# A change to a kernel

A Trainium2 kernel in raw Bass. Each change is traced through the code before it is run; then its result is given, and at the end why.

## The inputs

From the reference program:

~~~python
D_MODEL = 1024
BATCH = 1
SEQ = 512
DEPTH = 2
N_MEM = 256
N_MIXERS = 2
N_A = (DEPTH + 1) // 2
N_B = DEPTH // 2
MIX_WIDTH = D_MODEL
MEM_HEADS = 4
MEM_HEAD_DIM = MIX_WIDTH // 4 // MEM_HEADS
MEM_WIDTH = MEM_HEADS * MEM_HEAD_DIM
MIXER_WIDTH = MIX_WIDTH - MEM_WIDTH
GLA_HEADS = 4
GLA_DV = MIXER_WIDTH // GLA_HEADS
GLA_DK = GLA_DV // 2
GLA_HK = GLA_HEADS * GLA_DK
GLA_GATE_RANK = 16
GLA_GATE_TAU = 16.0
GLA_CHUNK = 64
GLA_IN = 2 * GLA_HK + MIXER_WIDTH + GLA_GATE_RANK + MEM_WIDTH + MIX_WIDTH
DIL_GROUPS = ((128, 1), (512, 4), (2048, 16))
DIL_HEADS = 6
DIL_HEAD_DIM = MIXER_WIDTH // DIL_HEADS
DIL_IN = len(DIL_GROUPS) * 3 * MIXER_WIDTH + MEM_WIDTH + MIX_WIDTH
ROPE_THETA = 500000.0
ROPE_DIM = DIL_HEAD_DIM // 4
NORM_EPS = 1e-6
GRID_W = 64
CTX_LEN = 256
MIX_WIDTH_2 = D_MODEL
NA_HEADS = 6
NA_HEAD_DIM = 64
NA_WIDTH = NA_HEADS * NA_HEAD_DIM
NA_WIN_H = 8
NA_WIN_W = 16
NA_QBLOCK = 16
NA_STRIP = NA_QBLOCK + NA_WIN_W
DIFF_HEADS = 4
DIFF_QK_DIM = 48
def setup_inputs(seed=0):
    out = dict(first_inputs(seed))
    for name, value in second_inputs(seed + 1).items():
        if name != "x":
            out[name + "_2"] = value
    return out
def setup_inputs(seed=0):
    import zlib
    import numpy as np
    out = dict(_drawn_inputs(seed))
    spreads = {}
    factors = {'mem_norm_w': 8.0,
     'norm_w': 2.84,
     'b_gate': 2.716,
     'gla_norm_w': 5.555,
     'na_rpb_2': 8.0,
     'diff_lk2_2': 8.0,
     'conv_b_2': 6.689,
     'conv_ln_b_2': 8.0}
    for name, (base, spread) in spreads.items():
        noise = np.random.default_rng([zlib.crc32(name.encode()), seed]).standard_normal(out[name].shape)
        drawn = base * np.exp(spread * noise) if base else spread * noise
        out[name] = __import__('jax').numpy.asarray(drawn.astype(out[name].dtype))
    for name, factor in factors.items():
        out[name] = (out[name] * factor).astype(out[name].dtype)
    return out
~~~

## The kernel

This version passes the check below. Parts that the changes do not touch are left out, as marked.

~~~python
from contextlib import ExitStack
import itertools
import math
import numpy as np
import concourse.bass as bass
from concourse import mybir
ALU = mybir.AluOpType
ACT = mybir.ActivationFunctionType
F32 = mybir.dt.float32
I32 = mybir.dt.int32
F32R = mybir.dt.float32r
AX_X = mybir.AxisListType.X
AX_XY = mybir.AxisListType.XY
P = 128
D = 1024
KT = D // P
T = 512
TT = T // P
NMEM = 256
CT = NMEM // P
# ... lines 21 to 23 left out
WCOLS = 512
WSLOTS = 3
# ... lines 26 to 32 left out
HT_BANKS = 5
DEPTH = 3
# ... lines 35 to 37 left out
GH, GK, GV = 4, 96, 192
GCHUNK = 64
GRANK = 16
GTAU = 16.0
BH, BD = 6, 128
BG = 3
DIL = 4
NH, ND = 6, 64
GRID_W, GRID_H = 64, 8
NQB = 4
STRIP = 32
DH, DD, DV = 4, 48, 96
DPAD = 64
# ... lines 51 to 57 left out
C_NK, C_NV, C_DK, C_DV, C_NQ, C_NG, C_DQ, C_DG, C_CA, C_CB, C_CG = (
    0, 384, 768, 1152, 1536, 1920, 2304, 2688, 3072, 3328, 3584)
# ... lines 60 to 66 stand in the diff
BIAS_KIND = (0, 1, 1, 2)
BIAS_OFF = (0, -8, -16)
RPB = NH * 15 * 31
# ... lines 70 to 100 left out
    for kind, block in enumerate((0, 1, 3)):
# ... lines 102 to 108 left out
def schedule():
    s = []
    add = lambda readers, *key: s.append((key, readers))
# ... lines 112 to 144 left out
    add("aa", "Ao", 2)
    add("vvvv", "AdS", 3)
# ... lines 147 to 157 stand in the diff
    add("", "wide", "wout", "A", 0, (2, 3))
    add("", "wlo", "wout", "A", 0, (2,))
    add("", "outs", "wout", "A", 0, (4, 5))
# ... lines 161 to 166 left out
    def modulation():
        n = next(chunk_no)
        if n:
            l, j = divmod(n - 1, MODS)
            add("v", "modC", l, j)
            if j == MODS - 1:
                add("", "modT", l)
        if n < 2 * MODS:
            add("v", "mod", *divmod(n, MODS))
# ... lines 176 to 184 stand in the diff
    add("av" * 4, "mT", "B")
    add("aav", "Bproj", 0, 2)
    add("vv", "mPV", "B")
    for h in range(BH):
# ... lines 189 to 191 left out
        if h + 1 < BH:
# ... lines 193 to 196 left out
            if h + 2 < BH:
                modulation()
# ... lines 199 to 209 stand in the diff
            modulation()
            add("avav", "BT", h)
            add("", "outs", "wout", "B", 0, (6, 7, 0, 1, 2, 3, 4))
# ... lines 213 to 218 left out
    for l in range(2):
        both = l == 0
        lat_ctx = "av" * both or "a"
        if both:
            add("vvv", "nkc", l)
        add("v" * 8, "hT", f"C{l}")
        add("aaa", "nk", l)
# ... lines 226 to 233 stand in the diff
        values = [("av", "dF", l, "v", g) for g in range(3)]
        for p in range(3):
            pair, before = (2 * p, 2 * p + 1), (2 * p - 2, 2 * p - 1)
# ... lines 237 to 253 left out
        def turn(slot):
            for n in (2 * slot - 2, 2 * slot - 1):
                if 0 <= n < len(turns):
                    add("a", "dX", l, *turns[n])
            for n in (2 * slot, 2 * slot + 1):
                if n < len(turns):
                    what, t = turns[n]
                    add("v" if t < TT else "a", "dP", l, what, t)
# ... lines 262 to 292 left out
    wide = [i for i, (key, _) in enumerate(s) if key in (("wout", "A"), ("wout", "B"), ("doT", 0, TT - 1))]
    bounds = [count(s[:i]) for i in wide] + [count(s)]
    heads = count(s[:[key for key, _ in s].index(("Bproj", 1, 0))])
    for key, readers in s:
# ... lines 297 to 321 left out
def out_jobs(key):
    tiles = out_tiles(key)
    return [(t, n) for pair in (tiles[0:2], tiles[2:3], tiles[3:4]) for n in range(2) for t in pair]
def split_jobs(key):
    if key[0] in ("nkc", "nq", "nvF", "Bproj"):
# ... lines 327 to 336 left out
    if key[0] in ("nq", "nvF", "gate", "dF") and n == 2 * groups:
        return [(g, c) for g in range(groups) for c in range(2)]
    return [(g, 0) for g in range(groups)]
def neighbour_units():
    return [(n, j) for n in range(NQB) for j in range(NH // 2)]
def neighbourhood(add, l):
# ... lines 343 to 354 stand in the diff
    def softmax(u):
# ... lines 356 to 367 stand in the diff
    for u, unit in enumerate(units):
        if l == 0 and u:
            product(u - 1)
# ... lines 371 to 380 stand in the diff
    product(len(units) - 1)
    assert not gates
def turn_banks(key):
# ... lines 384 to 387 left out
    slot = (6 + key[3] + CT * (key[1] == 0)) // 2 + (key[0] == "dX")
# ... lines 389 to 393 left out
def diff_stage(add, l, beside):
# ... lines 395 to 401 left out
    for n in range(len(items) + 2):
        if n >= 2:
# ... lines 404 to 410 left out
            rows = [(tiles[i - 1], 1)] if h == 1 and i else [(t, 0)] if n == 5 or (h == DH - 1 and i) else []
# ... lines 412 to 431 left out
                add("", "yx", l, tiles[i - 2])
            if h == 2 and i > 1 and l == 0:
                add("", "nx", tiles[i - 2])
# ... lines 435 to 440 left out
            add("v" if h == DH - 1 else "", "dPV", l, t, h)
# ... lines 442 to 455 stand in the diff
    if l == 0:
        add("", "nx", last)
        add("vvv", "nkc", 1)
def fixed_banks(key, i):
    kind = key[0]
# ... lines 461 to 474 left out
    if kind in ("hcT", "nkc", "nk"):
# ... lines 476 to 478 left out
    if kind in ("nS", "nT"):
# ... lines 480 to 484 left out
def hybrid_stack_kernel(nc, ins, consts, out):
    steps = schedule()
    base, readers, order_of = {}, [], {}
    for n, (key, who) in enumerate(steps):
# ... lines 489 to 493 left out
    for key, _ in steps:
        emptied = {"nE": ("nS", *key[1:]), "oN": ("dPV", *key[1:], DH - 1)}.get(key[0], key)
        if key[0] not in ("nS", "dPV"):
# ... lines 497 to 500 left out
    for key, who in steps:
# ... lines 502 to 512 left out
    with ExitStack() as ctx:
        def sb(name, shape, dt=F32):
            return ctx.enter_context(nc.sbuf_tensor(name, shape, dt))
        def sem(name):
            return ctx.enter_context(nc.semaphore(name))
        def dram(name, shape):
            return nc.dram_tensor(name, shape, F32, kind="Internal").ap()
        arena_cols = 29696
        with (nc.sbuf_tensor("arena", [P, arena_cols], F32) as arena, nc.sbuf_tensor("hT", [P, KT, T], F32) as hT,
              nc.sbuf_tensor("wring", [P, WSLOTS, KT * WCOLS], F32) as wring,
              nc.sbuf_tensor("branch", [P, KT, T], F32) as branch):
# ... lines 524 to 528 left out
        def at(off, *dims, parts=P):
            n = math.prod(dims)
            v = arena[0:parts, off:off + n]
            if len(dims) == 1:
                return v
            names = "abcde"[:len(dims)]
            sizes = {c: d for c, d in zip(names[1:], dims[1:])}
            return v.rearrange(f"p ({' '.join(names)}) -> p {' '.join(names)}", **sizes)
# ... lines 537 to 566 left out
        xn = at(6144, TT, D)
# ... lines 568 to 570 left out
        vrows2 = at(27552, P, parts=V_ROWS - V_EARLY)
# ... lines 572 to 574 left out
        memT = at(16768, KT, NMEM)
        glow = at(18816, T, parts=GRANK)
        gv = at(19328, TT, GH * GV)
# ... lines 578 to 582 left out
        gq = at(23440, GH, T, parts=GK)
# ... lines 584 to 588 left out
        gA = at(13056, 2, TT, P)
        gS = at(14080, T // GCHUNK, GV, parts=GK)
# ... lines 591 to 596 left out
        bgates = at(14336, 2, T)
# ... lines 598 to 623 left out
        cxn1 = at(22784, TT, D)
# ... lines 625 to 666 left out
        ebias_dram = [dram(f"ebias_dram{l}", [3, NH, 16, 15 * STRIP]) for l in range(2)]
        psum = ctx.enter_context(nc.psum_tensor("psum", [P, BANKS, BANK], F32))
# ... lines 669 to 674 stand in the diff
        dve_chain, act_chain, pool_chain = sem("dve_chain"), sem("act_chain"), sem("pool_chain")
        silu_c, sq_done, rstd_ready, xn_ready = (sem(n) for n in ("silu_c", "sq_done", "rstd_ready", "xn_ready"))
        av_rounded, av_rest0, av_rest1 = sem("av_rounded"), sem("av_rest0"), sem("av_rest1")
        wide_hi, wide_lo, wide_lo_pool, out_hi, out_lo = (sem(n) for n in (
            "wide_hi", "wide_lo", "wide_lo_pool", "out_hi", "out_lo"))
        split_hi, split_lo, head_lo, hi_ready, x0_saved, x0_back, xc_back = (sem(n) for n in (
            "split_hi", "split_lo", "head_lo", "hi_ready", "x0_saved", "x0_back", "xc_back"))
        mod_late = sem("mod_late")
        yo_w_hi, yo_w_lo, yo_x_hi, yo_x_lo = (sem(n) for n in ("yo_w_hi", "yo_w_lo", "yo_x_hi", "yo_x_lo"))
        last_hi, last_lo = sem("last_hi"), sem("last_lo")
        mod_in, gate_row, gate_saved, silu_zero, sums_ready = (sem(n) for n in (
            "mod_in", "gate_row", "gate_saved", "silu_zero", "sums_ready"))
        gla_abs, gla_soft, gla_cum, gla_exps, gla_qin, gla_keys, gla_sq, gla_rstd, gla_zero = (sem(n) for n in (
            "gla_abs", "gla_soft", "gla_cum", "gla_exps", "gla_qin", "gla_keys", "gla_sq", "gla_rstd", "gla_zero"))
        mem_negmax, mem_probs, mem_gated = sem("mem_negmax"), sem("mem_probs"), sem("mem_gated")
        rope_in, rope_done, dil_negmax, dil_probs, st_saved, st_in, dil_diff, dil_exp, dil_weighted, dil_out = (
            sem(n) for n in ("rope_in", "rope_done", "dil_negmax", "dil_probs", "st_saved", "st_in", "dil_diff",
                             "dil_exp", "dil_weighted", "dil_out"))
        fw_in, xc_in, x_final, x_saved, x_back, pads_zero, lam_in, lam_dots, lam_exps, lam_ready = (sem(n) for n in (
            "fw_in", "xc_in", "x_final", "x_saved", "x_back", "pads_zero", "lam_in", "lam_dots", "lam_exps",
            "lam_ready"))
        rpb_saved, ebias_saved, bias_ready = (sem(n) for n in ("rpb_saved", "ebias_saved", "bias_ready"))
        bias_in = [sem(f"bias_in{j}") for j in range(NH // 2)]
        nv_saved, strips_in, na_negmax, na_probs, ctx_negmax, ctx_probs = (sem(n) for n in (
            "nv_saved", "strips_in", "na_negmax", "na_probs", "ctx_negmax", "ctx_probs"))
        sub_scaled, gates_ready = sem("sub_scaled"), sem("gates_ready")
        diff_staged, diff_negmax, diff_w, o_sq, o_rstd = (sem(n) for n in (
            "diff_staged", "diff_negmax", "diff_w", "o_sq", "o_rstd"))
        conv_done, ln_var, ln_rstd, ln_done = (sem(n) for n in ("conv_done", "ln_var", "ln_rstd", "ln_done"))
        gmul_in, y_sq, y_rstd, x_new, out_saved = (sem(n) for n in ("gmul_in", "y_sq", "y_rstd", "x_new", "out_saved"))
        def bank(key, i):
            return psum[:, held[base[key] + i][0]]
        def claim(pe, key, i):
            for n in earlier[base[key] + i]:
                pe.wait_ge(evac[readers[n]], ordinal[n])
            return bank(key, i)
# ... lines 711 to 715 left out
        def evacuated(eng, key, i=-1):
            n = base[key] + i % njobs[key]
            eng.wait_ge(evac[readers[n]], ordinal[n])
        def cols_of(w, c0, n):
            return w.rearrange("(k p) c -> p k c", p=P)[:, :, c0:c0 + n]
        wa, wb, wout, wmem = ins["w_in_a"][0], ins["w_in_b"][0], ins["w_out"], ins["w_memkv"]
# ... lines 722 to 738 left out
        for h in range(BH):
            for g in range(BG):
                src = wb[:, g * 2304:(g + 1) * 2304].rearrange("(k p) (s c) -> p k s c", p=P, s=3)
# ... lines 742 to 757 left out
        chunk_at = {name: n for n, (name, *_) in enumerate(chunks)}
        def chunk(pe, name):
            n = chunk_at[name]
            pe.wait_ge(w_full[n % WSLOTS], loaded(n))
            return slot(n)
        def loads(n):
            return 3 if chunks[n][0][0] == "Bproj" else 1
        def slot(n):
            c = chunks[n][2]
            return wring[:, n % WSLOTS, 0:KT * c].rearrange("p (k c) -> p k c", c=c)
# ... lines 768 to 910 left out
        norms = {}
        for ph, src, dst, nt in (("m", memraw, memn, CT), ("A", x, xn, TT), ("B", x, xn, TT), ("c0", xc, cxcn, CT),
                                 ("F", x, cxn, TT), ("C0", x, cxn, TT), ("c1", xc, xc, CT), ("C1", x, cxn1, TT)):
# ... lines 914 to 937 left out
        norm_pe, n_tiles = {}, 0
# ... lines 939 to 965 left out
        def yo_rows(t, piece):
            rows = (0, 1, 2, 6, 7, 3, 4, 5)
# ... lines 968 to 988 left out
        def self_bias(pool, l, kind, j):
            if (l, kind) == (0, 0):
                pool.wait_ge(const_in, 48)
            pool.wait_ge(bias_in[j], 16 * GRID_H * (3 * l + kind + 1))
            v = bias[:, j]
            nc.gpsimd.tensor_tensor(v, v, na_mask[:, kind].unsqueeze(1).to_broadcast([P, 2, GRID_H * STRIP]),
                                    ALU.add).then_inc(bias_ready, 1)
        PT_BANKS = ((0, 4), (4, 3), (7, 4), (11, 4))
# ... lines 997 to 1004 stand in the diff
        mod_last = 2 * MODS - 1
        mod_after = {("mPV", "A"): 0, ("mPV", "B"): 1, ("BS", BH - 2): mod_last - 1, mod_key(mod_last - 2): mod_last}
# ... lines 1007 to 1041 left out
        def _(sp):
            def late_vectors():
                n_vec = 0
                def piece(r, c, src):
                    sp.dma_start(vrows2[r - V_EARLY:r - V_EARLY + src.shape[0], c:c + src.shape[1]], src).then_inc(vecs2_in, 16)
# ... lines 1047 to 1052 left out
                for l in range(2):
                    sw = ins["diff_subln_g_2"][l:l + 1]
                    for r in range(3):
                        f = r * P
                        while f < (r + 1) * P:
                            e = f % DV
                            n = min(DV - e, (r + 1) * P - f)
                            n_vec += piece(V_SUB + 3 * l + r, f - r * P, sw[:, e:e + n])
                            f += n
                for r, name in ((V_CB, "conv_b_2"), (V_LG, "conv_ln_g_2"), (V_LB, "conv_ln_b_2")):
# ... lines 1063 to 1069 stand in the diff
                sp.dma_start(bgate[:, 0:GH], ins["b_gate"][0].rearrange("(h p) -> p h", p=GK),
                             allow_slow_non_contiguous=True).then_inc(gla_in, 16)
# ... lines 1072 to 1076 left out
            for t in range(CT):
                sp.dma_start(memraw[:, t], ins["mem"][0, t * P:(t + 1) * P]).then_inc(mem_in[t], 16)
            for _, what, arg in sync_items():
                if what == "chunk":
                    name, src, c, last = chunks[arg]
                    if arg >= WSLOTS:
# ... lines 1083 to 1086 left out
                            full(sp, ("Av",), TT - 1)
                            last = ("memkv", 1)
# ... lines 1089 to 1095 stand in the diff
                        sp.dma_start(x, ins["x"][0].rearrange("(t p) d -> p t d", p=P)).then_inc(x_in, 16)
                    if arg == 2:
                        late_vectors()
                elif what == "ebias":
                    l, kind = arg
                    sp.wait_ge(rpb_saved, 48 * (l + 1))
                    for qq in range(16):
                        off = RPB_PAD + BIAS_OFF[kind] + 15 - qq
                        src = bass.AP(rpb_dram[l].tensor, off, [[465, NH], [31, 15], [1, STRIP]])
                        sp.dma_start(ebias_dram[l][kind, :, qq, :].rearrange("h (r c) -> h r c", c=STRIP),
                                     src).then_inc(ebias_saved, 16)
                elif what == "bias":
# ... lines 1108 to 1113 left out
                    for rq in range(GRID_H):
                        src = bass.AP(ebias_dram[l].tensor, (kind * NH + 2 * j) * 16 * 480 + (7 - rq) * STRIP,
                                      [[480, 16], [16 * 480, 2], [1, GRID_H * STRIP]])
                        sp.dma_start(bias[rq * 16:rq * 16 + 16, j], src).then_inc(bias_in[j], 16)
# ... lines 1118 to 1145 left out
                elif what == "x_again":
                    read_by_pe(sp, ("gate", "A", 7))
                    sp.dma_start(x, ins["x"][0].rearrange("(t p) d -> p t d", p=P)).then_inc(x_in, 16)
# ... lines 1149 to 1175 left out
        def _(pool):
# ... lines 1177 to 1205 left out
            for key, _ in steps:
# ... lines 1207 to 1240 left out
                elif kind == "wout":
# ... lines 1242 to 1247 left out
                    else:
                        read_by_pe(pool, ("BPV", BH - 1))
                        pool.dma_start(xc, ins["ctx_2"][0].rearrange("(t p) d -> p t d", p=P)).then_inc(xc_in, 16)
                        pool.dma_start(fw, ins["final_norm_w"].partition_broadcast(P)).then_inc(fw_in, 16)
# ... lines 1252 to 1262 left out
                elif kind == "nv":
                    l = key[1]
# ... lines 1265 to 1272 stand in the diff
                        self_bias(pool, l, n // 2 + 1, j)
# ... lines 1274 to 1302 left out
        def _(act):
            count = {"chain": 0}
            def chained(ins):
                count["chain"] += 1
                ins.then_inc(act_chain, 1)
                act.wait_ge(act_chain, count["chain"])
            def free(ins):
                ins.then_inc(evac["a"], 1)
            def move(out, in_, scale=1.0):
                return nc.scalar.activation(out, in_, ACT.Copy, scale=scale)
            def square(ph, t):
                src, dst, _, ss, _ = norms[ph]
                if ph == "c1":
                    dst = cxn1
                nc.scalar.activation(dst[:, t], src[:, t], ACT.Square, accum_out=ss[:, t:t + 1]).then_inc(sq_done, 1)
# ... lines 1318 to 1323 left out
                    square(ph, t)
# ... lines 1325 to 1336 stand in the diff
                    for t in range(CT):
# ... lines 1338 to 1347 left out
                elif kind == "split":
                    n = key[1]
                    at_, w, hi, _ = split_weights(n)
                    act.wait_ge(w_full[at_ % WSLOTS], loaded(at_))
                    split_place_free(act, n)
                    move(hi, w).then_inc(split_hi, 1)
                elif kind == "Aw":
                    for i in ((0,), (1, 2))[key[1]]:
                        at_, w, hi, _ = av_parts(i)
                        act.wait_ge(w_full[at_ % WSLOTS], loaded(at_))
                        move(hi, w).then_inc(av_rounded, 1)
                elif kind == "wide":
                    name, l, n, quarters = key[1:]
                    read_by_pe(act, ("Ao", GH - 1) if l == "A" else ("BS", BH - 1))
                    for q in quarters:
                        at_, w, hi, _ = wide_parts(name, l, n, q)
                        if q == quarters[0]:
                            act.wait_ge(w_full[at_ % WSLOTS], loaded(at_))
# ... lines 1366 to 1371 left out
                elif kind == "yb":
                    t, part = key[1:]
# ... lines 1374 to 1384 left out
                elif kind == "outs":
                    name, l, st, rows = key[1:]
# ... lines 1387 to 1629 left out
                elif kind == "dS":
# ... lines 1631 to 1635 left out
                    for half in range(2):
                        src = halves(t, half)
# ... lines 1638 to 1681 left out
                if key in mod_after:
# ... lines 1683 to 1686 left out
                    act.dma_start(mslots[n == mod_last - 1], cols_of(ins["w_mod_2"][n // MODS], n % MODS * MODC, MODC)).then_inc(
                        mod_late if n == mod_last - 1 else mod_in, 16)
        @block.vector
        def _(dve):
# ... lines 1691 to 1698 left out
            def mul(out, a, b):
                return nc.vector.tensor_tensor(out, a, b, ALU.mult)
            def scaled(out, a, s):
                return nc.vector.tensor_scalar(out, a, s, None, ALU.mult)
            def norm_scale(ph, t):
                src, dst, _, _, rs = norms[ph]
                dve.wait_ge(rstd_ready, norm_no[ph, t])
                scaled(dst[:, t], src[:, t], rs[:, t:t + 1]).then_inc(xn_ready, 1)
# ... lines 1707 to 1710 left out
            def conv_taps(l, n):
                total = CF * TAPS
                width = T if l else T + HALO + NMEM
                for done in range(taps[l], min(taps[l] + n, total)):
# ... lines 1715 to 1718 left out
                    src, dst = u[:, f, tap:tap + width], y[f][:, 0:width]
# ... lines 1720 to 1736 left out
                p1, p2 = dprob(n, 0, width), dprob(n, 1, width)
                nc.vector.scalar_tensor_tensor(p1, p2, w, p1, ALU.mult, ALU.add).then_inc(diff_w, 1)
# ... lines 1739 to 1750 stand in the diff
                    for l in range(2):
                        chained(scaled(subw[:, l], vec[:, V_SUB + 3 * l:V_SUB + 3 * l + 3], 1.0 - lam_init[l]))
# ... lines 1753 to 1778 left out
                elif kind == "modT":
# ... lines 1780 to 1787 left out
                    mul(gatev.rearrange("p c k -> p k c"), b[:, 2], per_feature(V_GPOST)).then_inc(gate_row, 1)
# ... lines 1789 to 1811 left out
                elif kind == "yc":
                    t, part = key[1:]
                    dve.wait_ge(yo_x_hi, yo_xs.index((t, part)) + 1)
# ... lines 1815 to 1818 left out
                elif kind == "outs":
                    name, l, st, rows = key[1:]
# ... lines 1821 to 1839 left out
                elif kind in ("hT", "hcT"):
                    l, c, hi, lo, n = ((int(key[1][1]), 0, hT_hi, hT_lo2, T) if kind == "hT" else
                                       (key[1], 1, hcT_hi, hcT_lo, NMEM))
                    if (kind, l) == ("hcT", 1):
                        read_by_pe(dve, key)
                        temp = cxn1[:, 2].rearrange("p (a b) -> p a b", a=2)
                    else:
                        temp = fullx if l == 0 else at(27008, 2, T)
                    for k in range(KT):
                        i, c0 = divmod(k * n, T)
                        v = temp[:, k % 2, 0:n]
                        if (kind, l) == ("hT", 1) and k >= KT // 2:
# ... lines 1852 to 1871 left out
                elif kind == "Aproj":
# ... lines 1873 to 1891 left out
                    mul(gq[:, h], gq[:, h], t1).then_inc(gla_qin, 1)
# ... lines 1893 to 1936 left out
                                                   full(dve, key, i)[:, :].rearrange("p (h k q) -> p h k q", h=2, k=CT)))
# ... lines 1938 to 1948 stand in the diff
                        free(mul(branch[:, 6 + j], full(dve, key, j)[:, :], branch[:, 6 + j]))
# ... lines 1950 to 1958 left out
                elif kind in ("wout", "woutl"):
# ... lines 1960 to 1962 left out
                    if kind == "wout" and ph == "B":
                        dve.wait_ge(x0_back, 16)
                        read_by_pe(dve, ("BPV", BH - 1))
                        dve.wait_ge(dil_out, BH)
# ... lines 1967 to 2029 left out
                elif kind == "Bw":
# ... lines 2031 to 2049 left out
                    mul(v, v, b_w[:, 1:3, 1].unsqueeze(3).to_broadcast([P, 2, TT, P])).then_inc(dil_weighted, 1)
                elif kind == "BT":
                    h = key[1]
                    if h:
                        read_by_pe(dve, ("BPV", h - 1))
                    for i in (1, 3):
# ... lines 2056 to 2061 stand in the diff
                    if h:
                        dve.wait_ge(dil_out, h)
# ... lines 2064 to 2066 left out
                    mul(branch[:, h], branch[:, h], bsum).then_inc(dil_out, 1)
# ... lines 2068 to 2244 left out
                elif kind == "cvZ":
                    l = key[1]
                    for i in range(njobs[key]):
# ... lines 2248 to 2251 left out
                        mul(dst, dst, csilu[st][:, f]).then_inc(ln_done, 1)
# ... lines 2253 to 2272 left out
        def _(pe):
            def done(ins_):
                ins_.then_inc(psum_full, 1)
            def product(out, pairs):
                pairs = list(pairs)
                for i, (lhsT, rhs) in enumerate(pairs):
                    ins_ = nc.tensor.matmul(out, lhsT, rhs, start=i == 0, stop=i == len(pairs) - 1)
                return ins_
            def features(out, w, c0, m, rhs):
                return product(out, ((w[:, k, c0:c0 + m], rhs[:, k]) for k in range(KT)))
            def turn_tokens(pe, key, src, k):
                b = claim(pe, key, k)
                for t in range(TT):
                    ins_ = turn(b[:, t * P:(t + 1) * P], src[:, t, k * P:(k + 1) * P])
                done(ins_)
            def split_features(key, i, g, context, blocks=range(KT)):
# ... lines 2289 to 2291 left out
                first = key[0] in ("Aqk", "Bproj") or key[1] in ("A", "B")
# ... lines 2293 to 2314 stand in the diff
                    x_hi, x_lo = (v[:, k, tt * P:(tt + 1) * P] for v in (hi, lo))
                    if first:
                        pe.wait_ge(out_lo, out_count(name, l, st, k))
                        if (name, l, n, q) in wide_pool:
                            pe.wait_ge(wide_lo_pool, wide_pool.index((name, l, n, q)) + 1)
                        else:
                            pe.wait_ge(wide_lo, wlo_list.index((name, l, n, q)) + 1)
                    for p, (v, w) in enumerate(((x_hi, rounded), (x_lo, rounded), (x_hi, rest[:, k]))):
                        ins_ = nc.tensor.matmul(out, v, w, start=i + p == 0, stop=(i, p) == (KT - 1, 2))
                return ins_
            def tokens(out, lhs, t, w, c0, n):
                return product(out, ((lhs[:, k, t * P:(t + 1) * P], w[:, k, c0:c0 + n]) for k in range(KT)))
            def turn(out, in_):
                n = in_.shape[0]
# ... lines 2329 to 2334 stand in the diff
                    pe.wait_ge(vecs_in, VECS_IN)
                    done(turn(claim(pe, key, 0)[:, 0:V_EARLY], vrows))
                elif kind == "vecT":
                    pe.wait_ge(vecs2_in, VECS2_IN)
# ... lines 2339 to 2366 left out
                elif kind == "nk":
                    l = key[1]
                    src = norms[f"C{l}"][1]
                    parts = [split_weights(split_at[("nkc", l), g])[2:] for g in range(3)]
                    banks = [claim(pe, key, g) for g in range(3)]
# ... lines 2372 to 2387 left out
                elif kind == "gate" and key[1] == "C1":
# ... lines 2389 to 2394 stand in the diff
                    for i in range(4):
                        b = claim(pe, key, i)
                        for j in range(2):
                            k = 2 * i + j
                            for t in range(CT):
                                ins_ = turn(b[:, j * NMEM + t * P:j * NMEM + (t + 1) * P], memn[:, t, k * P:(k + 1) * P])
# ... lines 2401 to 2418 stand in the diff
                        for k in range(KT - 1):
                            b = claim(pe, key, k) if t == 0 else bank(key, k)
                            turn(b[:, t * P:(t + 1) * P], xn[:, t, k * P:(k + 1) * P])
                    norm_in("B")
# ... lines 2423 to 2432 stand in the diff
                    for i in range(4):
# ... lines 2434 to 2480 left out
                elif kind == "AdS":
# ... lines 2482 to 2486 left out
                    for i in range(4):
                        b = claim(pe, key, i)
                        for n in range(T // GCHUNK - 1):
# ... lines 2490 to 2493 left out
                            ins_ = product(b[0:GK, DS_BANK[n][1] * GV:(DS_BANK[n][1] + 1) * GV],
                                           [(gkot[lo:lo + GCHUNK, h % 2, t], gv[lo:lo + GCHUNK, t, h * GV:(h + 1) * GV])])
                        done(ins_)
                elif kind == "Ao":
# ... lines 2498 to 2513 stand in the diff
                    evacuated(pe, ("qm", ph), 0)
                    evacuated(pe, ("qm", ph), 1)
# ... lines 2516 to 2523 left out
                elif kind == "mT":
                    ph = key[1]
                    for i in range(8):
                        pe.wait_ge(mem_probs, 8 * "AB".index(ph) + i + 1)
# ... lines 2528 to 2544 left out
                elif kind == "AoT":
                    evacuated(pe, ("Ao", GH - 1))
                    for f in range(6):
                        b = claim(pe, key, f)
                        for t in range(TT):
                            ins_ = turn(b[:, t * P:(t + 1) * P], go[:, t, f * P:(f + 1) * P])
# ... lines 2551 to 2557 stand in the diff
                    for g in range(BG):
# ... lines 2559 to 2608 left out
                elif kind in ("nv", "dP"):
                    l = key[1]
                    if kind == "nv":
                        src, tiles = nvF, [(t, t) for t in range(TT + CT)]
                        evacuated(pe, ("nvF", l), 4)
                        evacuated(pe, ("nvF", l), 5)
                    else:
                        what, t = key[2:]
                        src, tiles = dF[what], [(0, t)]
                        for i in range(njobs["dF", l, what, 2]):
                            evacuated(pe, ("dF", l, what, 2), i)
                    for i, t in tiles:
                        b = claim(pe, key, i)
                        rows, tt = (src[0], t) if t < TT else (src[1], t - TT)
# ... lines 2623 to 2637 left out
                elif kind == "nS":
# ... lines 2639 to 2645 left out
                    for part in range(2):
                        for half in range(2):
                            rows = slice(64 * half, 64 * half + ND)
# ... lines 2649 to 2654 left out
                elif kind == "nT":
# ... lines 2656 to 2658 left out
                    src = nprob[u % len(neighbour_units()) % DEPTH]
# ... lines 2660 to 2814 left out
def kernel(**inputs):
# ... lines 2816 to 2818 left out
    arrays, ins, consts = {}, {}, {}
# ... lines 2820 to 2822 left out
        ins[name] = nc.dram_tensor(f"in_{name}", a.shape, mybir.dt.from_np(a.dtype), kind="ExternalInput").ap()
    for name, a in constants().items():
        arrays[f"const_{name}"] = a
        consts[name] = nc.dram_tensor(f"const_{name}", a.shape, mybir.dt.from_np(a.dtype), kind="ExternalInput").ap()
# ... lines 2827 to 2830 left out
~~~

## The check

Each version is built for the chip and then run in the instruction-level simulator with its race detector on. The run must end, and the outputs must be finite and agree with the reference within bounds. A version can fail by a data race, a semaphore race, a deadlock, NaN or inf, wrong values, a read of memory that it has not written, or a refusal by the build. The simulator fills memory that was never written with NaN and refuses most reads of bytes that still belong to an earlier tile. The race detector takes semaphore waits and drains, with what follows from them, as order. Queue order serves between TensorE's matmuls and transposes, except in the row-tile case below; on another engine it does not order a compute instruction's write after an earlier compute instruction's read, whatever the distance. It also counts as data races, when nothing orders them, two engines on one PSUM bank and 32-partition quadrant, reads included; two matmuls from different row tiles of one tiling mode into one bank and quadrant; and two Pool instructions in which different Q7 cores both read or both write the same 16 partitions, the cores being counted from each operand's start partition. A wait on an engine's compute instruction covers its earlier compute instructions. Most reads of SBUF or PSUM bytes last written under another tensor's name are refused, padding included.

## Change 1, to the kernel above

~~~diff
--- before.py
+++ after.py
@@ -60,7 +60,7 @@
 A_Q, A_K, A_V, A_G, A_M, A_GATE = 0, 384, 768, 1536, 1552, 1808
 V_C, V_MEM, V_NORM, V_GPRE, V_GPOST, V_GLA, V_SUB, V_CB, V_LG, V_LB = 0, 16, 24, 40, 56, 72, 75, 81, 85, 89
 V_BM = 93
-V_EARLY = V_GLA
+V_EARLY = V_NORM
 V_ROWS = V_BM + 2 * 3 * D // P
 CW_ROWS = 2 * TAPS
 STRIP_START = (0, 8, 24, 32)
@@ -147,11 +147,11 @@
     add("a", "gate", "A", 4)
     add("aa", "Ao", 3)
     add("a", "gate", "A", 5)
+    add("", "wide", "wout", "A", 0, (0, 1))
+    add("av", "qm", "A")
     add("v" * 6, "AoT")
-    add("av", "qm", "A")
     add("a" * 8, "mS", "A")
     add("a", "gate", "A", 6)
-    add("", "wide", "wout", "A", 0, (0, 1))
     add("a", "gate", "A", 7)
     add("av" * 4, "mT", "A")
     add("", "outs", "wout", "A", 0, (0, 1, 2, 3))
@@ -176,9 +176,10 @@
     add("v" * 8, "wout", "A")
     modulation()
     add("v" * 8, "hT", "B")
-    for i in range(5):
+    for i in range(4):
         add("a", "gate", "B", i)
     add("av", "qm", "B")
+    add("a", "gate", "B", 4)
     add("a" * 8, "mS", "B")
     for g in range(2):
         add("aav", "Bproj", 0, g)
@@ -199,11 +200,11 @@
             add("avav", "BT", h)
             add("aav", "Bproj", h + 1, 2)
         else:
-            modulation()
             for n in range(2):
                 add("", "wide", "wout", "B", n, (0, 1, 2, 3))
                 add("", "wlo", "wout", "B", n, (0, 1, 2, 3))
             add("a", "gate", "B", 5)
+            modulation()
             add("", "Bw", h)
             add("a", "gate", "B", 6)
             add("a", "gate", "B", 7)
@@ -226,8 +227,8 @@
         for f in range(CF):
             add("av" + "av" * both, "cv", l, f)
         add("av" * 3, "nvF", l)
+        add(lat_ctx * 3, "nq", l)
         add("aaaavv", "nv", l)
-        add(lat_ctx * 3, "nq", l)
         neighbourhood(add, l)
         keys = [("av", "dF", l, "k", g) for g in range(3)]
         queries = [(lat_ctx, "dF", l, "q", g) for g in range(3)]
@@ -343,12 +344,13 @@
     units = neighbour_units()
     gates = [step for i in range(KT) for step in ((("a", "gate", "C0", i), ("a", "gatec", "C0", i)) if l == 0 else
                                                   (("", "gatep", "C1", i), ("a", "gate", "C1", i)))]
-    def filled(n):
-        for _ in range(n):
-            step = gates.pop(0)
-            add(*step)
-            if step[1:] == ("gate", f"C{l}", NH // 2 - 1):
-                add("", "gS", l, 0)
+    def filled():
+        step = gates.pop(0)
+        add(*step)
+        return step[1:] == ("gate", f"C{l}", NH // 2 - 1)
+    def silu(due):
+        if due:
+            add("", "gS", l, 0)
     def product(u):
         n, j = units[u]
         add("v" * (j == NH // 2 - 1), "nPV", l, n, j)
@@ -356,12 +358,12 @@
         if u < len(units):
             add("", "nM", l, *units[u])
             add("", "nE", l, *units[u])
-    filled(1)
+    silu(filled())
     for u in range(DEPTH):
         add("aa", "nS", l, *units[u])
         if u < 2 and l == 0:
             softmax(u)
-        filled(1)
+        silu(filled())
         if u < 2 and l:
             softmax(u)
     add("", "nW", l, *units[0])
@@ -371,10 +373,17 @@
         add("av", "nT", l, *unit)
         if u + 1 < len(units):
             add("", "nW", l, *units[u + 1])
-        softmax(u + 2)
-        if l and u:
-            product(u - 1)
-        filled(1)
+        if gates[0][1] == ("gate" if l else "gatec"):
+            if l and u:
+                product(u - 1)
+            due = filled()
+            softmax(u + 2)
+        else:
+            softmax(u + 2)
+            if l and u:
+                product(u - 1)
+            due = filled()
+        silu(due)
         add("", "taps", l, ("n", u), 2 - l)
         if u + DEPTH < len(units):
             add("aa", "nS", l, *units[u + DEPTH])
@@ -442,14 +451,17 @@
     before, last = tiles[-2:]
     for half in range(2):
         add("", "yo", l, last, half, 0)
+    if l == 0:
+        add("", "yx", l, before)
     add("", "oN", l, last)
+    if l == 0:
+        add("", "nx", before)
     add("v", "doT", l, last)
     if l == 0:
         add("vvvv", "hcT", 1)
-    add("", "yx", l, before)
+    else:
+        add("", "yx", l, before)
     add("v", "yo", l, last, 0, 1)
-    if l == 0:
-        add("", "nx", before)
     add("v", "yo", l, last, 1, 1)
     assert not todo
     add("", "yx", l, last)
@@ -669,6 +681,7 @@
         psum_full = sem("psum_full")
         evac = {"a": sem("evac_scalar"), "v": sem("evac_vector")}
         w_full = [sem(f"w_full{i}") for i in range(WSLOTS)]
+        kv_first = sem("kv_first")
         vecs_in, vecs2_in, gla_in, const_in, mem_first, x_in = (sem(n) for n in (
             "vecs_in", "vecs2_in", "gla_in", "const_in", "mem_in0", "x_in"))
         mem_in = [mem_first, sem("mem_in1")]
@@ -997,8 +1010,8 @@
         PT_TILES = (1, 2, 3, 4, 5, 6, 7, 8, 9, 10, 11, 12, 13, 14, 15)
         DS_BANK = {0: (0, 0), 1: (1, 0), 2: (0, 1), 3: (1, 1), 4: (3, 0), 5: (2, 0), 6: (3, 1)}
         DS_LAST = (2, 3, 5, 6)
-        VECS_IN = 16 * 7
-        VECS2_IN = 16 * 21
+        VECS_IN = 16 * 4
+        VECS2_IN = 16 * 24
         X_SAVED = (16, 16 * (1 + TT))
         def mod_key(n):
             return ("mod", *divmod(n, MODS))
@@ -1063,7 +1076,7 @@
                     n_vec += piece(r, 0, ins[name].rearrange("l (r c) -> (l r) c", c=P))
                 n_vec += piece(V_BM, 0, ins["b_mod_2"].rearrange("l (r c) -> (l r) c", c=P))
                 sp.dma_start(crows, ins["conv_w_2"].rearrange("l k c -> (l k) c")).then_inc(vecs2_in, 16)
-                assert 16 * (n_vec + 1) == VECS2_IN, n_vec
+                assert 16 * (n_vec + 4) == VECS2_IN, n_vec
                 for q, name in enumerate(("diff_lq1_2", "diff_lk1_2", "diff_lq2_2", "diff_lk2_2")):
                     sp.dma_start(lam_v[:, :, q, :], ins[name].partition_broadcast(P)).then_inc(lam_in, 16)
                 sp.dma_start(wgu, ins["w_gate_up"][0]).then_inc(gla_in, 16)
@@ -1089,7 +1102,10 @@
                         if name[0] == "yo":
                             read_by_pe(sp, ("dF", name[1], "q", 2))
                         read_by_pe(sp, last)
-                    for i in range(loads(arg)):
+                    if arg == 0:
+                        sp.dma_start(slot(arg)[:, 0:KT // 2], src[:, 0:KT // 2]).then_inc(kv_first, 16)
+                        sp.dma_start(slot(arg)[:, KT // 2:], src[:, KT // 2:]).then_inc(w_full[0], 16)
+                    for i in range(loads(arg) if arg else 0):
                         dst, part = (slot(arg), src) if loads(arg) == 1 else (slot4(arg)[:, :, i], src[:, :, i])
                         sp.dma_start(dst, part).then_inc(w_full[arg % WSLOTS], 16)
                     if arg == 0:
@@ -1265,8 +1281,9 @@
                     evacuated(pool, key, 3)
                     evacuated(pool, key, 5)
                     pool.dma_start(nv_dram[l].rearrange("(t p) c -> p t c", p=P), vnat).then_inc(nv_saved, 16)
+                elif kind == "nq":
                     for j in range(NH // 2):
-                        self_bias(pool, l, 0, j)
+                        self_bias(pool, key[1], 0, j)
                 elif kind == "nS":
                     l, n, j = key[1:]
                     if n in (0, 2):
@@ -1325,12 +1342,12 @@
             def rows(r, src, n):
                 act.dma_start(vrows[r:r + n, :], src).then_inc(vecs_in, 16)
             act.dma_start(ident[:, :], consts["ident"]).then_inc(vecs_in, 16)
+            rows(V_MEM, ins["mem_norm_w"].rearrange("(r c) -> r c", c=P), KT)
             rows(V_C, ins["c_2"][0].rearrange("(r c) -> r c", c=P), KT)
             rows(V_C + KT, ins["c_ctx_2"].rearrange("(r c) -> r c", c=P), KT)
-            rows(V_MEM, ins["mem_norm_w"].rearrange("(r c) -> r c", c=P), KT)
-            rows(V_NORM, ins["norm_w"].rearrange("l (r c) -> (l r) c", c=P), 2 * KT)
-            rows(V_GPRE, ins["g_pre_2"].rearrange("l (r c) -> (l r) c", c=P), 2 * KT)
-            rows(V_GPOST, ins["g_post_2"].rearrange("l (r c) -> (l r) c", c=P), 2 * KT)
+            for r, name in ((V_NORM, "norm_w"), (V_GPRE, "g_pre_2"), (V_GPOST, "g_post_2")):
+                act.dma_start(vrows2[r - V_EARLY:r - V_EARLY + 2 * KT, :],
+                              ins[name].rearrange("l (r c) -> (l r) c", c=P)).then_inc(vecs2_in, 16)
             for key, _ in steps:
                 kind = key[0]
                 if kind == "vecT" and key[1] == 0:
@@ -1739,12 +1756,12 @@
             for key, _ in steps:
                 kind = key[0]
                 if kind == "vecT" and key[1] == 0:
+                    for t in range(CT):
+                        norm_scale("m", t)
                     free(nc.vector.tensor_copy(vec[:, 0:V_EARLY], full(dve, key, 0)[:, 0:V_EARLY]))
                     evacuated(dve, key)
                     nc.vector.tensor_reduce(group_sum, ident[:, :].rearrange("p (g c) -> p c g", c=GROUP)[:, 0:2], AX_X,
                                             ALU.add).then_inc(sums_ready, 1)
-                    for t in range(CT):
-                        norm_scale("m", t)
                 elif kind == "vecT":
                     free(nc.vector.tensor_copy(vec[:, V_EARLY:], full(dve, key, 0)[:, 0:V_ROWS - V_EARLY + 2 * CW_ROWS]))
                     evacuated(dve, key)
@@ -1938,11 +1955,6 @@
                 elif key == ("mPV", "B"):
                     for j in range(2):
                         free(nc.vector.tensor_copy(branch[:, 6 + j], full(dve, key, j)[:, :]))
-                elif key[:2] == ("gate", "B") and key[2] >= 6:
-                    evacuated(dve, key)
-                    evacuated(dve, ("mPV", "B"))
-                    i = key[2]
-                    mul(branch[:, i], branch[:, i], bgates[:, i - 6]).then_inc(mem_gated, 1)
                 elif kind == "mPV":
                     for j in range(2):
                         evacuated(dve, ("gate", key[1], 6 + j))
@@ -2056,6 +2068,11 @@
                         n0, n = PT_BANKS[i]
                         free(nc.vector.tensor_copy(bprobT[:, n0:n0 + n],
                                                    full(dve, key, i)[:, 0:n * P].rearrange("p (n q) -> p n q", q=P)))
+                    if h == BH - 1:
+                        evacuated(dve, ("mPV", "B"))
+                        for i in (6, 7):
+                            evacuated(dve, ("gate", "B", i))
+                            mul(branch[:, i], branch[:, i], bgates[:, i - 6]).then_inc(mem_gated, 1)
                 elif kind == "BPV":
                     h = key[1]
                     evacuated(dve, key, 1)
@@ -2293,22 +2310,24 @@
                 x_hi, x_lo, width = (hcT_hi, hcT_lo, NMEM) if context else (hT_hi, hT_lo if first else hT_lo2, T)
                 b = claim(pe, key, i) if 0 in blocks else bank(key, i)
                 new = {("gate", "B", 0): ("hT", "B")}.get(key)
-                if key[0] == "nkc" and i == 0:
-                    evacuated(pe, ("hcT", key[1]), 3)
                 for k in blocks:
+                    if key[0] == "nkc" and i == 0 and k % 2 == 0:
+                        evacuated(pe, ("hcT", key[1]), k // 2)
                     if new and i == 0:
                         evacuated(pe, new, k)
                     for p, (w, v) in enumerate(((hi, x_hi), (hi, x_lo), (lo, x_hi))):
                         ins_ = nc.tensor.matmul(b[0:hi.shape[2], 0:width], w[:, k], v[:, k], start=k + p == 0, stop=(k, p) == (KT - 1, 2))
                 if KT - 1 in blocks:
                     done(ins_)
-            def split_tokens(out, name, l, t, n, first):
+            def split_tokens(out, name, l, t, n, first, part=None):
                 st, tt = divmod(t, TT)
                 hi, lo = out_parts[st]
                 order = range(KT) if l == "A" else (6, 7, 0, 1, 2, 3, 4, 5)
                 at_ = chunk_at[name, l, n]
                 rest = wring_r[:, at_ % WSLOTS].rearrange("p (k c) -> p k c", c=WCOLS)
                 for i, k in enumerate(order):
+                    if part is not None and (k >= 6) != part:
+                        continue
                     q = k // 2
                     room = wide_room[name, l][4 * n + q] + k % 2 * WCOLS
                     rounded = arena_r[:, room:room + WCOLS]
@@ -2329,6 +2348,13 @@
                 return nc.tensor.transpose(out, in_, ident[0:n, 0:n])
             def norm_in(ph):
                 pe.wait_ge(xn_ready, norm_pe[ph])
+            def early_rows(key):
+                pe.wait_ge(xn_ready, norm_pe[key[1]] - 1)
+                src = norms[key[1]][1]
+                for k in range(HT_BANKS):
+                    b = claim(pe, key, k)
+                    for t in range(TT - 1):
+                        turn(b[:, t * P:(t + 1) * P], src[:, t, k * P:(k + 1) * P])
             for key, _ in steps:
                 kind = key[0]
                 if kind == "vecT" and key[1] == 0:
@@ -2389,6 +2415,8 @@
                     split_features(key, 0, 0, 0, range(KT // 2, KT))
                 elif split_jobs(key) or kind == "gatec":
                     for i, (g, context) in enumerate(split_banks(key, njobs[key])):
+                        if kind == "nkc" and i == 2:
+                            early_rows(("hT", f"C{key[1]}"))
                         split_features(key, i, g, context)
                 elif kind == "memT":
                     norm_in("m")
@@ -2401,18 +2429,22 @@
                         done(ins_)
                 elif kind == "memkv":
                     l = key[1]
-                    w = chunk(pe, key)
-                    if l == 0:
-                        evacuated(pe, ("memT",), 2)
-                        evacuated(pe, ("memT",), 3)
-                    b = claim(pe, key, 0)
-                    for j in range(2):
-                        ins_ = features(b[:, j * NMEM:(j + 1) * NMEM], w, j * P, P, memT)
-                    done(ins_)
-                    b = claim(pe, key, 1)
-                    for t in range(CT):
-                        ins_ = tokens(b[:, t * 256:(t + 1) * 256], memT, t, w, 256, 256)
-                    done(ins_)
+                    w = slot(chunk_at[key])
+                    banks = [claim(pe, key, i) for i in range(2)]
+                    pe.wait_ge(kv_first, 16)
+                    if l:
+                        chunk(pe, key)
+                    low, high = range(KT // 2), range(KT // 2, KT)
+                    for j, i, ks in ((0, 0, low), (0, 1, low), (0, 0, high), (0, 1, high), (1, 0, range(KT)), (1, 1, range(KT))):
+                        if (l, j, i, ks) == (0, 0, 0, high):
+                            chunk(pe, key)
+                        for k in ks:
+                            if (l, j, i) == (0, 0, 0):
+                                evacuated(pe, ("memT",), k // 2)
+                            a, c = ((w[:, k, j * P:(j + 1) * P], memT[:, k]), (memT[:, k, j * P:(j + 1) * P], w[:, k, 256:512]))[i]
+                            ins_ = nc.tensor.matmul(banks[i][:, j * NMEM:(j + 1) * NMEM], a, c, start=k == 0, stop=k == KT - 1)
+                        if j:
+                            done(ins_)
                 elif key == ("hT", "B"):
                     for t in range(TT - 1):
                         pe.wait_ge(xn_ready, norm_pe["B"] - TT + 1 + t)
@@ -2423,10 +2455,15 @@
                     for k in range(KT - 1):
                         done(turn(bank(key, k)[:, (TT - 1) * P:], xn[:, TT - 1, k * P:(k + 1) * P]))
                     turn_tokens(pe, key, xn, KT - 1)
+                elif key == ("hT", "A"):
+                    norm_in("A")
+                    for k in range(KT):
+                        turn_tokens(pe, key, xn, k)
                 elif kind == "hT":
                     norm_in(key[1])
-                    for k in range(KT if key[1] in "AB" else HT_BANKS):
-                        turn_tokens(pe, key, norms[key[1]][1], k)
+                    src = norms[key[1]][1]
+                    for k in range(HT_BANKS):
+                        done(turn(bank(key, k)[:, (TT - 1) * P:], src[:, TT - 1, k * P:(k + 1) * P]))
                 elif kind == "hcT":
                     norm_in(f"c{key[1]}")
                     src = norms[f"c{key[1]}"][1]
@@ -2498,16 +2535,17 @@
                     h = key[1]
                     evacuated(pe, ("AA", h), 0)
                     evacuated(pe, ("AdS", h), 3)
-                    for i in range(2):
-                        b = claim(pe, key, i)
-                        for t in (2 * i, 2 * i + 1):
-                            o = b[:, (t % 2) * GV:(t % 2 + 1) * GV]
-                            ins_ = nc.tensor.matmul(o, gA[:, h % 2, t], gv[:, t, h * GV:(h + 1) * GV], start=True, stop=False)
+                    outs = [claim(pe, key, t // 2)[:, (t % 2) * GV:(t % 2 + 1) * GV] for t in range(TT)]
+                    for pair in ((0, 2), (1, 3)):
+                        for t in pair:
+                            nc.tensor.matmul(outs[t], gA[:, h % 2, t], gv[:, t, h * GV:(h + 1) * GV], start=True, stop=False)
+                        for t in pair:
                             for half in range(2):
                                 lo = half * GCHUNK
-                                ins_ = nc.tensor.matmul(o[lo:lo + GCHUNK], gq[:, h, t * P + lo:t * P + lo + GCHUNK],
+                                ins_ = nc.tensor.matmul(outs[t][lo:lo + GCHUNK], gq[:, h, t * P + lo:t * P + lo + GCHUNK],
                                                         gS[:, 2 * t + half], start=False, stop=True)
-                        done(ins_)
+                            if t % 2:
+                                done(ins_)
                 elif kind == "mS":
                     ph = key[1]
                     l = "AB".index(ph)
@@ -2551,7 +2589,14 @@
                         done(ins_)
                 elif kind in ("wout", "woutl"):
                     for i, (t, n) in enumerate(out_jobs(key)):
-                        done(split_tokens(claim(pe, key, i)[:, :], "wout", key[1], t, n, t == 0))
+                        if key != ("wout", "A") or i >= 2:
+                            done(split_tokens(claim(pe, key, i)[:, :], "wout", key[1], t, n, t == 0))
+                        elif i == 0:
+                            pair = out_jobs(key)[0:2]
+                            for j, (u, m) in enumerate(pair):
+                                split_tokens(claim(pe, key, j)[:, :], "wout", "A", u, m, u == 0, part=False)
+                            for j, (u, m) in enumerate(pair):
+                                done(split_tokens(bank(key, j)[:, :], "wout", "A", u, m, u == 0, part=True))
                 elif kind == "BS":
                     h = key[1]
                     p = h % 2
~~~

### Trace

**Step 1. Inventory, in diff order.**
- `V_EARLY = V_NORM` (72 to 24): row split between `vrows` and `vrows2`.
- Mixer A schedule: `wide` quarters (0, 1) and `qm` move ahead of `AoT`.
- Mixer B: `gate B 4` goes after `qm B`, and one `modulation()` after `gate B 5`.
- `nq` now precedes `nv`.
- `neighbourhood`: `filled`/`silu` split, order of `softmax` and gates conditional.
- `diff_stage` tail: for l == 0, `yx before` and `nx before` move ahead of `doT last` and `hcT 1`.
- New semaphore `kv_first`; `VECS_IN`, `VECS2_IN` and its assert; chunk 0 loaded in two halves.
- Pool: `self_bias` of kind 0 moves to `nq`.
- ACT: row DMAs reordered, three now into `vrows2`.
- DVE: `norm_scale("m")` before the `vecT` copy; the `gate B` 6/7 products move into `BT`.
- PE: `nkc` waits per k; `split_tokens(part)`; `early_rows`; `memkv`; `hT`; `Ao`; `wout A` jobs 0 and 1.

**Step 2. Vector rows.** Early DMAs are ident, mem, c and c_ctx, so 4 × 16 = `VECS_IN`. The old late total was 21, with `n_vec + 1` = 21 and `n_vec` = 20. The new assert gives 16 × 24 = `VECS2_IN`, and three ACT DMAs make up the difference. `V_ROWS` = 93 + 48 = 141, so `vrows2` holds 117 partitions, within 128. Does a reader of `V_NORM` run before `vecT` 1? That step's place is left out; nothing is concluded.

**Step 3. `norm_scale("m")` first on DVE.** It waits for `rstd_ready`. Would ACT first need the vector copy? ACT's `vecT 0` branch opens with `for t in range(CT):`, apparently the memory squares; its body is left out. No cycle shows in print.

**Step 4. `memkv`.** For l = 0 the order is bank 0 low, bank 1 low, bank 0 high, bank 1 high, then j = 1 in each bank. The start at k = 0 for j = 1 clears the bank's bits, but the j = 0 group in that bank is already finished, so nothing of it is lost (the Trainium skill's PSUM page says a start clears bits, not data). Low waits for `kv_first` 16, and high adds `chunk`, which is w_full[0] at 16 from the second half alone. `evacuated(pe, ("memT",), k // 2)` covers k = 0..7. `done` comes for job 0, then job 1.

**Step 5. `Ao`.** Pair (0, 2) opens in banks 0 and 1 and is completed before pair (1, 3) starts. Starting t = 1 therefore clears bits only of the finished t = 0. `done` follows t = 1, then t = 3, matching jobs 0 and 1. This holds.

**Step 6. `wout A` jobs 0 and 1.** With `part=False`, k = 0..5 go to both banks, start on i + p == 0. With `part=True`, k = 6, 7 follow, stop at (7, 2). The two groups sit in separately claimed banks, and each `done` follows its final part.

**Step 7. Gated memory rows in B.** The removed branch waited for the gate and for `mPV B`. Both waits reappear in `BT` at h == 5, for i in (6, 7). ACT evacuates those gates before its share of `BT`, and `outs B` comes after `BT`. Two increments of `mem_gated` remain, so no wait was lost.

**Step 8. `wide` and `nq` moves.** `wide A` still waits for `read_by_pe(act, ("Ao", GH - 1))`. Its rooms and SP's chunk order are left out. Pool now waits for `bias_in` before saving `nv`; whether SP's order puts a wait on `nv_saved` before the bias load is not printed. Both stay open.

**Step 9. `neighbourhood`.** Each unit still takes one `filled`, one `softmax` and, at l = 1, one `product`. `gates[0]` is read before the pop. At l = 0 there are 16 gate steps against 1 + 3 + 12 = 16 pops. The list stays nonempty at each test, and the assert is satisfied.

**Step 10. `early_rows`.** It runs inside `nkc` at i == 2 and claims five banks while `nkc` uses three. A cycle would need one of them to be a bank of `nkc` job 2. The five and three fit eight banks, though `fixed_banks` is not printed in full. It transposes tiles 0, 1, 2 after `xn_ready` reaches `norm_pe - 1`, so tile 3 is assumed last. The later `hT` step adds tile 3 only.

**Step 11. The `diff_stage` tail at l = 0.** Old order: `doT last`, `hcT 1`, `yx before`, `yo last 0`, `nx before`. New order: `yx before`, `oN last`, `nx before`, `doT last`, `hcT 1`. What does `hcT 1` write on DVE? For `(kind, l) == ("hcT", 1)` the line is `temp = cxn1[:, 2].rearrange("p (a b) -> p a b", a=2)`, and `v = temp[:, k % 2, 0:n]` is the scratch for k = 0..7 with n = 256. So columns 0..255 and 512..767 of `cxn1` tile 2 are scratch.

What does `nx before` write? The norms entry is `("C1", x, cxn1, TT)`, and `norm_scale` does `scaled(dst[:, t], src[:, t], ...)`, so it writes the finished row block `cxn1[:, t]`. `before, last = tiles[-2:]`. The tile list is not printed, but `early_rows` treats tiles 0..2 as ready before the final one, so last is 3 and before is 2.

**Step 12. Followed with numbers.** Formerly DVE used `cxn1[:, 2]` as scratch in `hcT 1`, then `nx 2` put normalised tile 2 over it. Now `nx 2` writes the 1024 normalised columns, then `hcT 1` writes scratch over 512 of them: k = 0 into 0..255, k = 1 into 512..767, ending with k = 6 and k = 7. No later step rewrites tile 2; `nx last` writes tile 3. In `nkc 1` at i == 2 PE transposes `src[:, 2, k * P:(k + 1) * P]`, so k = 0, 1, 4, 5 take context-norm intermediates for 128 of 512 tokens.

Is it rather a race? PE reaches `early_rows` after `evacuated(pe, ("hcT", 1), k // 2)` for all four jobs, which follow DVE's work on the scratch. `nx` and `hcT` write on one engine in program order, with evacuation steps between. The bytes are finite and belong to the same tensor, so NaN and the stale-tile refusal do not apply.

**Step 13. Forecast.** The open places (bias order, `vecT` 1, wide rooms) are only possible faults. The overwritten tile 2 occurs on every schedule and spoils layer 1's input for 128 tokens, hence the attention keys and values of others. Finite but wrong outputs are expected.

Verdict before the run: it gives wrong values (chance of passing: 8 in 100).

### Result

The version failed with a data race.

~~~text
RaceCondition: Single-core race (core 0)
WRITE(arena) without proper synchronization with prior op WRITE(arena) which is DVE instruction #1286, but this WRITE is only synchronized with DVE instructions through #1285.
Prior Instruction I-5655 : DVE TensorScalarPtr wait:S[rstd_ready]>=25 out=[dt.float32@arena_set+24832:[[29696, 128], [1, 1024]]] in=[dt.float32@arena_set+2048:[[29696, 128], [1, 1024]], dt.float32@stat_set+168:[[680, 128], [1, 1]]] op0=AluOpType.mult reverse0=False op1=AluOpType.bypass reverse1=False apply_transpose=False is_tensor_scalar_addr=False is_scalar_tensor_tensor=False is_tensor_tensor_scan=False negate_second_output=False  update:S[xn_ready]++1
Current Instruction I-5667 : DVE TensorScalarPtr wait:S[hi_ready]>=34 out=[dt.float32@arena_set+24832:[[29696, 128], [1, 256]]] in=[dt.float32@psum_set:[[4096, 128], [1, 256]], dt.float32@modv_set+33:[[64, 128], [1, 1]], dt.float32@modv_set+49:[[64, 128], [1, 1]]] op0=AluOpType.mult reverse0=False op1=AluOpType.add reverse1=False apply_transpose=False is_tensor_scalar_addr=False is_scalar_tensor_tensor=False is_tensor_tensor_scan=False negate_second_output=False  update:S[dve_chain]++1
  Fi
~~~

## Trying a fix

Steps 11 and 12 found this overlap; the detector rejects its write order before any values. I-5655 (arena 24832, 1024 columns) is `nx before`; I-5667 is `hcT 1` scratch, covered only through #1285. Tile 2's `yx`, likely with a square into `cxn1`, and `nx` must follow `hcT 1`.

~~~diff
--- before.py
+++ after.py
@@ -452,14 +452,11 @@
     for half in range(2):
         add("", "yo", l, last, half, 0)
-    if l == 0:
-        add("", "yx", l, before)
     add("", "oN", l, last)
-    if l == 0:
-        add("", "nx", before)
     add("v", "doT", l, last)
     if l == 0:
         add("vvvv", "hcT", 1)
-    else:
-        add("", "yx", l, before)
+    add("", "yx", l, before)
+    if l == 0:
+        add("", "nx", before)
     add("v", "yo", l, last, 0, 1)
     add("v", "yo", l, last, 1, 1)
~~~

The scratch in `cxn1[:, 2]` is used up before `yx before` starts tile 2's norm, and `nx before` waits for its `rstd_ready`, so the finished tile survives until `early_rows`. Step counts and the order of tiles 2 and 3 stay. `nx before` still runs ahead of `yo last 0`, unlike the original order, but reads nothing of it as far as printed. A second fault in layer 1, hidden so far, is the larger risk. Chance of passing: 82 in 100.

The patched version passed the check.

The pass bears out that, with the scratch left in `cxn1[:, 2]`, tile 2's norm has to come after `hcT 1`. The patch cures the fault, with no run on a chip. The waits that order the moved norm after the scratch are not all printed; the clean run shows only that they suffice. It gives up the early `yx before` and `nx before` at l == 0; only `nx before` ahead of `yo last 0` is left of that reordering. That `yx` holds the square was a guess at left-out lines, and moving `yx` was not tested alone. The scratch line was another place to mend, but the free columns are not printed.

## Why change 1 failed

The check's text decides the case: outside TensorE, queue order is not taken as order, so two overlapping DVE writes need a wait or a drain that covers the first. Before change 1, `hcT 1` came first, and the norm write that followed waited on `rstd_ready`; likely that wait covered the scratch.

A chip would be harmed: even in program order the scratch spoils the finished tile before `early_rows` transposes it (not run).

The trace in hindsight. Step 12 found the overlap but dismissed the race with "`nx` and `hcT` write on one engine in program order, with evacuation steps between". It took DVE queue order as an order and named no wait in `hcT` that covers the `norm_scale` increment. The check's text grants queue order only between TensorE instructions. The Trainium skill's VectorE page also warns that the DRAIN emitted after every DVE op does not make a same-engine read after write safe, a neighbouring case to these two writes.

The race stopped the run, so step 13 should have forecast a data race rather than wrong values. Step 12 is also loose in one number: `early_rows` loops over `range(HT_BANKS)`, which is 5, so it takes k = 0 to 4. The scratch hits the columns of k = 5 as well, but `early_rows` does not read them; the lines that do are not printed.

To carry over. When a schedule change swaps two DVE steps that write the same bytes, check both whose data survives and which semaphore wait or drain covers the first write; program order on DVE does not satisfy the race detector.
